# A change to a kernel

A Trainium2 kernel in raw Bass. Each change is traced through the code before it is run; then its result is given, and at the end why.

## The inputs

From the reference program:

~~~python
D_MODEL = 1024
BATCH = 1
SEQ = 512
DEPTH = 1
HEAD_DIM = 64
Q_BLOCK = 128
NSA_Q_HEADS = 8
NSA_KV_GROUPS = 2
NSA_HPG = NSA_Q_HEADS // NSA_KV_GROUPS
CMP_BLOCK = 32
CMP_STRIDE = 16
CMP_HIDDEN = 4 * HEAD_DIM
SLC_BLOCK = 64
N_SELECT = 16
N_LOCAL_FORCED = 2
WIN = 512
DIL_PATTERNS = ((128, 1), (512, 4), (2048, 16))
DIL_HPG = 4
DIL_HEADS = DIL_HPG * len(DIL_PATTERNS)
REL_BUCKETS = 32
REL_MAX_DIST = 2048
N_HEADS_TOTAL = NSA_Q_HEADS + DIL_HEADS
D_FF = 2816
EPS = 1e-6
NEG = -1e30
BIG = 1e30
NSA_Q_W = NSA_Q_HEADS * HEAD_DIM
NSA_KV_W = NSA_KV_GROUPS * HEAD_DIM
DIL_W = DIL_HEADS * HEAD_DIM
PROJ_WIDTHS = (NSA_Q_W, NSA_KV_W, NSA_KV_W, NSA_KV_W, NSA_KV_W, NSA_KV_W, NSA_KV_W,
               3 * NSA_Q_HEADS, DIL_W, DIL_W, DIL_W, D_MODEL, D_MODEL)
PROJ_WIDTH = sum(PROJ_WIDTHS)
BRANCH_A_W = NSA_Q_W
BRANCH_B_W = DIL_HPG * HEAD_DIM
kernel_name = "hybrid_nsa_dilated_macaron_block"
_drawn_inputs = setup_inputs
def setup_inputs(seed: int = 0) -> dict:
    key = jax.random.key(seed)
    ks = jax.random.split(key, 24)
    def w(k, shape, fan_in):
        return jax.random.normal(k, shape, jnp.float32) * fan_in ** -0.5
    def gain(k):
        return 1.0 + 0.05 * jax.random.normal(k, (DEPTH, D_MODEL), jnp.float32)
    L = DEPTH
    return {
        "x": jax.random.normal(ks[0], (BATCH, SEQ, D_MODEL), jnp.float32),
        "ffn1_norm_pre": gain(ks[1]),
        "ffn1_w_gu": w(ks[2], (L, D_MODEL, 2 * D_FF), D_MODEL),
        "ffn1_w_down": w(ks[3], (L, D_FF, D_MODEL), D_FF),
        "ffn1_norm_post": gain(ks[4]),
        "mix_norm_pre": gain(ks[5]),
        "w_in": w(ks[6], (L, D_MODEL, PROJ_WIDTH), D_MODEL),
        "cmp_pos_k": 0.1 * jax.random.normal(ks[7], (L, CMP_BLOCK, HEAD_DIM), jnp.float32),
        "cmp_w1_k": w(ks[8], (L, CMP_BLOCK * HEAD_DIM, CMP_HIDDEN), CMP_BLOCK * HEAD_DIM),
        "cmp_w2_k": w(ks[9], (L, CMP_HIDDEN, HEAD_DIM), CMP_HIDDEN),
        "cmp_pos_v": 0.1 * jax.random.normal(ks[10], (L, CMP_BLOCK, HEAD_DIM), jnp.float32),
        "cmp_w1_v": w(ks[11], (L, CMP_BLOCK * HEAD_DIM, CMP_HIDDEN), CMP_BLOCK * HEAD_DIM),
        "cmp_w2_v": w(ks[12], (L, CMP_HIDDEN, HEAD_DIM), CMP_HIDDEN),
        "w_branch_nsa": w(ks[13], (L, BRANCH_A_W, D_MODEL), BRANCH_A_W),
        "w_branch_dil": w(ks[14], (L, BRANCH_B_W, D_MODEL), BRANCH_B_W),
        "w_out": w(ks[15], (L, D_MODEL, D_MODEL), D_MODEL),
        "mix_norm_post": gain(ks[16]),
        "ffn2_norm_pre": gain(ks[17]),
        "ffn2_w_gu": w(ks[18], (L, D_MODEL, 2 * D_FF), D_MODEL),
        "ffn2_w_down": w(ks[19], (L, D_FF, D_MODEL), D_FF),
        "ffn2_norm_post": gain(ks[20]),
        "rel_bias": 0.1 * jax.random.normal(ks[21], (REL_BUCKETS, N_HEADS_TOTAL), jnp.float32),
    }
def setup_inputs(seed=0):
    import zlib
    import numpy as np
    out = dict(_drawn_inputs(seed))
    spreads = {}
    factors = {'cmp_pos_k': 5.941, 'ffn2_norm_post': 3.745}
    for name, (base, spread) in spreads.items():
        noise = np.random.default_rng([zlib.crc32(name.encode()), seed]).standard_normal(out[name].shape)
        drawn = base * np.exp(spread * noise) if base else spread * noise
        out[name] = __import__('jax').numpy.asarray(drawn.astype(out[name].dtype))
    for name, factor in factors.items():
        out[name] = (out[name] * factor).astype(out[name].dtype)
    return out
~~~

## The kernel

This version passes the check below. Parts that the changes do not touch are left out, as marked.

~~~python
import math
import concourse.bass as bass
import numpy as np
from concourse import mybir
F32 = mybir.dt.float32
F32R = mybir.dt.float32r
ALU = mybir.AluOpType
ACT = mybir.ActivationFunctionType
AX_X = mybir.AxisListType.X
P = 128
S, D, F = 512, 1024, 2816
NT = S // P
KD = D // P
KF = F // P
HD = 64
NSA_H, NSA_G, HPG = 8, 2, 4
DIL_H, SLOTS = 12, 4
CB, CS = 32, 16
NCMP = (S - CB) // CS + 1
CPAD = 32
BUCKETS, MAX_DIST = 32, 2048
EPS = 1e-6
SCALE = HD ** -0.5
MASKED = 1e30
BIGGEST = 3e38
QN = 0
KCMP, VCMP, KSLC, VSLC, KWIN, VWIN = (NSA_H * HD + i * NSA_G * HD for i in range(6))
GN = NSA_H * HD + 6 * NSA_G * HD
QD = GN + 3 * NSA_H
KDL = QD + DIL_H * HD
VDL = KDL + DIL_H * HD
GA = VDL + DIL_H * HD
GB = GA + D
DIL_KEYS = 2 * P
NSA_W = 640
CMP_W = 1024
D0_W = 384
D12_W = 256
NSA_AT, CMP_AT = 0, NSA_W
# ... lines 40 to 42 left out
TAB_W = D2_AT + D12_W
assert TAB_W == 5 * S
BIAS_PARTS = ((0, 1), (2, 3, 4))
BIAS_BANKS = (4, 5, 6, 4, 5)
CMP_ZERO = CB - 1 + CS * (CPAD - 1)
W = 2048
UP, DOWN = KF, KF // 2
FFN1 = 0
PROJ = FFN1 + UP + DOWN
NPROJ, NV, NCOMP = 10, 4, 4
MIX = PROJ + NPROJ
GATE = MIX + NV + NCOMP
NGATE = 8
BDIL = GATE + NGATE
BNSA = BDIL + 1
OUT = BNSA + 2
FFN2 = OUT + 4
STEPS = FFN2 + UP + DOWN
PAIR_PROJ = UP
PAIR_GATE = PAIR_PROJ + NV
PAIR_FFN2 = PAIR_GATE + NGATE
def bucket(d):
    d = np.maximum(d, 0)
    exact = BUCKETS // 2
    large = exact + (np.log(np.maximum(d, exact).astype(np.float32) / np.float32(exact))
                     / np.float32(math.log(MAX_DIST / exact)) * (BUCKETS - exact)).astype(np.int32)
    return np.where(d < exact, d, np.minimum(large, BUCKETS - 1))
# ... lines 70 to 103 left out
def place(row):
    kind, _, t, _ = row
    return (t // 2 * 2 if t % 2 else 4 + t // 2) + (kind == "w") * (1 if t % 2 else 2)
def layer_kernel(nc, x, g1_pre, w1_gu, w1_down, g1_post, gm_pre, w_in, pos_k, cw1_k, cw2_k,
                 pos_v, cw1_v, cw2_v, w_bn, w_bd, w_out, gm_post, g2_pre, w2_gu, w2_down, g2_post,
                 rel, onehot, out):
    DIL, CMP, NSA = units()
    NDU, NNU = len(DIL), len(NSA)
    N0 = NDU + NT
    K = 1024
    ARENA = 207 * K
    base = (nc.sbuf_base + 31) // 32 * 32
    nc.alloc_sbuf_tensor("arena", [P, ARENA], mybir.dt.uint8)
    def at(name, offset, shape, dt=F32):
        return nc.alloc_sbuf_tensor_at(name, [P] + shape, dt, offset=base + offset)
    xres = at("xres", 0, [KD, S])
# ... lines 120 to 124 left out
    R = 96 * K
    Y = R + 88 * K
    SM = Y + 16 * K
    hT_hi = at("hT_hi", R, [KF * S], F32R)
    hT_lo = at("hT_lo", R + 44 * K, [KF * S], F32R)
    ysb = at("ysb", Y, [KD, S])
# ... lines 131 to 136 left out
    x_sq = at("x_sq", R + 28 * K, [KD, S])
    onehot_sb = at("onehot_sb", R + 56 * K, [TAB_W])
    bias_vec = at("bias_vec", R + 68 * K, [TAB_W])
    o_tok = at("o_tok", R, [NT, D])
    qn = at("qn", R, [4, S])
    kv4 = at("kv4", R + 8 * K, [4, S])
    qd = at("qd", R + 16 * K, [6, S])
# ... lines 144 to 188 left out
    def small(name, shape, dt=F32):
        t = at(name, o[0], shape, dt)
        o[0] += (4 * int(np.prod(shape)) + 31) // 32 * 32
        assert o[0] <= ARENA
        return t
    sq = small("sq", [S])
    acc = small("acc", [S])
# ... lines 196 to 198 left out
    ident = small("ident", [P])
    ones = small("ones", [P])
    eps = small("eps", [1])
    gains = small("gains", [6, KD])
    sd = small("sd", [NT])
    rstd = small("rstd", [NT])
# ... lines 205 to 215 left out
    ps = nc.alloc_psum_tensor("ps", [P, 8, S], F32)
    vec_dram = nc.dram_tensor("bias_by_distance", [20, TAB_W], F32, kind="Internal").ap()
    rep_n = nc.dram_tensor("bias_rows_sparse", [P, NSA_H, NSA_W], F32, kind="Internal").ap()
    rep_d0 = nc.dram_tensor("bias_rows_dense", [P, SLOTS, D0_W], F32, kind="Internal").ap()
    rep_d1 = nc.dram_tensor("bias_rows_strided4", [P, SLOTS, D12_W], F32, kind="Internal").ap()
    rep_d2 = nc.dram_tensor("bias_rows_strided16", [P, SLOTS, D12_W], F32, kind="Internal").ap()
    rep_c = nc.dram_tensor("bias_rows_compressed", [CPAD, NSA_H, CMP_W], F32, kind="Internal").ap()
    st_dram = nc.dram_tensor("dilated_stats", [S, 16], F32, kind="Internal").ap()
    c_dram = nc.dram_tensor("dilated_weights", [S, 8], F32, kind="Internal").ap()
    sem = lambda name: nc.alloc_semaphore(name)
    raw_loaded = [sem("raw_loaded0"), sem("raw_loaded1")]
    hi_half, g1_loaded = sem("hi_half"), sem("g1_loaded")
    g_scaled, up_scaled, x_summed = sem("g_scaled"), sem("up_scaled"), sem("x_summed")
    hi_ready, lo_ready, w_used = sem("hi_ready"), sem("lo_ready"), sem("w_used")
    x_loaded = [sem(f"x_loaded{t}") for t in range(NT)]
    small_loaded, gains_loaded, x_sums = sem("small_loaded"), sem("gains_loaded"), sem("x_sums")
# ... lines 232 to 236 left out
    y_done, y_squared, y_summed = sem("y_done"), sem("y_squared"), sem("y_summed")
    ss_done, sd_ready, rstd_ready, rb_ready = sem("ss_done"), sem("sd_ready"), sem("rstd_ready"), sem("rb_ready")
    x_scaled, x_new, x_new_pool, x_squared = sem("x_scaled"), sem("x_new"), sem("x_new_pool"), sem("x_squared")
    xhi_ready, xlo_ready, gates_scaled, gn_scaled, rstd_s_done = (
        sem("xhi_ready"), sem("xlo_ready"), sem("gates_scaled"), sem("gn_scaled"), sem("rstd_s_done"))
    rstd_s_ready = sem("rstd_s_ready")
    oT_done, o_copied, out_stored = sem("oT_done"), sem("o_copied"), sem("out_stored")
    biases_loaded, bias_n_loaded, cmp_loaded = sem("biases_loaded"), sem("bias_n_loaded"), sem("cmp_loaded")
    wg_loaded, wg_hi_ready, wg_lo_ready = sem("wg_loaded"), sem("wg_hi_ready"), sem("wg_lo_ready")
    gn_done, gates_ready = sem("gn_done"), sem("gates_ready")
# ... lines 247 to 268 left out
    MODES = ((0, 0), (0, 1), (1, 0))
# ... lines 270 to 272 left out
    def stat_dil(row):
        _, j, t, _ = row
        g, slot = j // SLOTS, j % SLOTS
        if g == 0:
            return st_0[:, t, 0, slot:slot + 1], st_0[:, t, 1, slot:slot + 1]
        return (st_p[:, t, 2 * (g - 1), slot:slot + 1], st_p[:, t, 2 * (g - 1) + 1, slot:slot + 1])
    def stat_nsa(turn):
        def of(row):
            i = 8 * (turn % 2) + place(row)
            return stat_m[:, i:i + 1], stat_d[:, i:i + 1]
        return of
    def stats_of(u):
        return stat_dil if u < NDU else stat_nsa((u - N0) // 5)
    def paired_views(dst, c):
        out = []
        for h in range(2):
            to = dst[:, c % 2, :].rearrange("p (k h g d) -> p k h g d", h=2, g=2, d=HD)[:, :, h]
            of = ring_raw[:, c % 2, :].rearrange("p (k g h d) -> p k g h d", h=2, g=2, d=HD)[:, :, :, h]
            out.append((to, of))
        return out
    def y_event(p, m):
        if p == 1:
            return (w_used, OUT + m // 2 + 1) if m % 2 else (y_done, KD - 1 + m // 2 + 1)
        first, end = (0, PROJ) if p == 0 else (KD - 1 + 4, STEPS)
        return (y_done, first + m + 1) if m < KD - 1 else (w_used, end)
    def xlo_event(r, m):
        return xlo_ready, KD * r + m + 1
    def x_event(r, m):
        if r in (1, 2):
            return x_new_pool, KD * (r - 1) + m + 1
        if r and m % 2:
            return x_new_pool, 2 * KD + m // 2 + 1
        return x_new, (m + 1 if r == 0 else KD + m // 2 + 1)
    def square_of(p, m):
        return acc if m == 0 else sq if m % 2 else sq_mix if p == 1 else sq_ffn
    def b_event(m):
        return (b_done, m + 1) if m < KD - 1 else (w_used, BDIL + 1)
    def a_event(m):
        return (a_done, m + 1 - m // 4) if m % 4 < 3 else (w_used, BNSA + m // 4 + 1)
    ALL = DIL + CMP + NSA
    NU = len(ALL)
    block = nc.Block()
    with block:
        @block.sync
        def _(sp):
            for t in range(NT):
                sp.dma_start(x_tok[:, t, :], x[t * P:t * P + P, :]).then_inc(x_loaded[t], 16)
            def load(i, c, first, second):
                if not (isinstance(i, int) and 2 * i + c < 2):
                    sp.wait_ge(lo_ready, 2 * i + (c - 1))
                for dst, src in (first, second):
                    sp.dma_start(dst, src).then_inc(raw_loaded[c % 2], 16)
            def view(c, inner):
                return ring_raw[:, c % 2, :].rearrange("p (k c) -> p k c", c=inner)
            def load_up(w_gu, base, i, u):
                v = view(base + u, 256)
                load(i, base + u,
                     (v[:, :, 0:P], by_k(w_gu[:, bass.ds(i * (2 * P) + u * P, P)])),
                     (v[:, :, P:256], by_k(w_gu[:, bass.ds(i * (2 * P) + (u * P + F), P)])))
            def load_down(w_down, base, i, u):
                v = view(base + u, D)
                load(i, base + u, (v[:, 0, :], w_down[bass.ds(i * (4 * P) + 2 * u * P, P), :]),
                     (v[:, 1, :], w_down[bass.ds(i * (4 * P) + (2 * u + 1) * P, P), :]))
            def load_cols(n, w, c0):
                v = view(n, 256)
                src = by_k(w[:, c0:c0 + 256])
                load(0, n, (v[:, 0:4, :], src[:, 0:4, :]), (v[:, 4:8, :], src[:, 4:8, :]))
            def load_two(n, w, c0, c1):
                v = view(n, 256)
                load(0, n, (v[:, :, 0:P], by_k(w[:, c0:c0 + P])), (v[:, :, P:256], by_k(w[:, c1:c1 + P])))
            def load_ffn(w_gu, w_down, base):
                for u in range(2):
                    load_up(w_gu, base, 0, u)
                with sp.Fori(1, UP // 2) as i:
                    for u in range(2):
                        load_up(w_gu, base, i, u)
                load_down(w_down, base + UP, 0, 0)
                with sp.Fori(0, (DOWN - 1) // 2) as i:
                    for u in range(1, 3):
                        load_down(w_down, base + UP, i, u)
# ... lines 353 to 374 left out
            for i in range(4):
                load_cols(OUT + i, w_out, 256 * i)
            load_ffn(w2_gu, w2_down, FFN2)
            for i in range(4):
                sp.wait_ge(o_copied, 2 * i + 2)
                sp.dma_start(out[:, 256 * i:256 * i + 256].rearrange("(t p) d -> p t d", p=P),
                             o_tok[:, :, 256 * i:256 * i + 256]).then_inc(out_stored, 16)
            sp.wait_ge(out_stored, 64)
        @block.gpsimd
        def _(pool):
            pool.memset(ident[:, :], 0.0).then_inc(consts, 1)
            pool.memset(ones[:, :], 1.0).then_inc(consts, 1)
            pool.memset(eps[:, :], EPS).then_inc(consts, 1)
# ... lines 388 to 393 left out
            pool.dma_start(tab[0:BUCKETS, :], rel).then_inc(small_loaded, 16)
            pool.dma_start(onehot_sb[0:BUCKETS + 1, :], onehot).then_inc(small_loaded, 16)
            def add_y(r):
                for m in range(1, KD, 2) if r == 3 else range(KD):
                    pool.wait_ge(x_scaled, KD * (r - 1) + m + 1)
                    pool.tensor_tensor(xres[:, m, :], xres[:, m, :], ysb[:, m, :], ALU.add).then_inc(x_new_pool, 1)
            def sum_squares(r):
                for m in range(1, KD):
                    pool.wait_ge(x_squared, KD * (r - 1) + m + 1)
                    if m > 1:
                        pool.wait_ge(x_summed, (KD - 1) * (r - 1) + m - 1)
                    pool.tensor_tensor(acc[:, :], x_sq[:, 0, :] if m == 1 else acc[:, :], x_sq[:, m, :],
                                       ALU.add).then_inc(x_summed, 1)
            pool.wait_ge(vec_copied, 5)
            pool.dma_start(vec_dram, bias_vec[0:20, :]).then_inc(vec_stored, 16)
# ... lines 409 to 416 left out
            def spread(rows, step, first, width):
                n, heads, w = rows.shape
                return bass.AP(tensor=rows.tensor, offset=first, ap=[[heads * w - step, n], [w, heads], [1, width]])
# ... lines 420 to 455 left out
            for g in range(3):
                for r in range(4):
                    c = e_n[:, 0, r, :] if g == 0 else c_p[:, r, g - 1, :]
                    pool.tensor_tensor(o_dil[:, g, r, :, :], o_dil[:, g, r, :, :],
                                       c.unsqueeze(2).broadcast_to([P, SLOTS, HD]), ALU.mult).then_inc(odil_scaled, 1)
            add_y(2)
            sum_squares(2)
            add_y(3)
        @block.scalar
        def _(act):
            def hi(i, c, paired=False):
                act.wait_ge(raw_loaded[c % 2], 32 * i + 32 * (c // 2 + 1))
                if not (isinstance(i, int) and 2 * i + c < 2):
                    act.wait_ge(w_used, 2 * i + (c - 1))
                for dst, src in paired_views(ring_hi, c) if paired else [(ring_hi[:, c % 2, :], ring_raw[:, c % 2, :])]:
                    e = act.activation(dst, src, ACT.Copy)
                e.then_inc(hi_ready, 1)
            def hi_halves(n):
                act.wait_ge(raw_loaded[n % 2], 32 * (n // 2 + 1))
                act.wait_ge(w_used, n - 1)
                for half, done in ((slice(0, W // 2), hi_half), (slice(W // 2, W), hi_ready)):
                    act.activation(ring_hi[:, n % 2, half], ring_raw[:, n % 2, half], ACT.Copy).then_inc(done, 1)
            def root(i):
                act.wait_ge(ss_done, i)
                act.activation(sd[:, :], ps[:, 4 if i % 2 else 6, 0:S:P], ACT.Sqrt, scale=1.0 / D,
                               bias=eps[:, :]).then_inc(sd_ready, 1)
            def warm_root():
                act.wait_ge(consts, 6)
                act.activation(warm[:, :], eps[:, :], ACT.Sqrt, scale=1.0 / D, bias=eps[:, :])
            def round_x(r, g, chunks=range(KD)):
                for m in chunks:
                    act.wait_ge(*x_event(r, m))
                    act.activation(xn_hi[:, m, :], xres[:, m, :], ACT.Copy, scale=gains[:, g, m:m + 1]).then_inc(xhi_ready, 1)
                    if r:
                        act.activation(x_sq[:, m, :], xres[:, m, :], ACT.Square).then_inc(x_squared, 1)
            def take_y(p, m):
                if m == 0:
                    warm_root()
                act.wait_ge(*y_event(p, m))
                if m >= 3:
                    act.wait_ge(y_summed, 7 * p + m - 2)
                act.activation(square_of(p, m)[:, :], ps[:, m, :], ACT.Square).then_inc(y_squared, 1)
                act.activation(ysb[:, m, :], ps[:, m, :], ACT.Copy)
            def ffn(base, pair0, h0, p):
                def up(i, u):
                    act.wait_ge(g_scaled, 2 * i + (h0 + u + 1))
                    act.activation(silu_g[:, u, :], silu_g[:, u, :], ACT.Silu).then_inc(act_read, 1)
                    if not (isinstance(i, int) and 2 * i + u == 0):
                        hi(i, base + u + 2)
                    act.wait_ge(h_ready, 2 * i + (h0 + u + 1))
                    act.activation(hT_hi[:, bass.ds(i * (2 * S) + u * S, S)], h_f32[:, u, :], ACT.Copy).then_inc(hhi_ready, 1)
                hi(0, base + 2)
                if p:
                    root(4)
                for u in range(2):
                    up(0, u)
                    for c in BIAS_PARTS[u] if p == 0 else ():
                        act.wait_ge(vec_mm, c + 1)
                        act.activation(bias_vec[0:20, c * S:c * S + S], ps[0:20, BIAS_BANKS[c], :], ACT.Copy,
                                       scale=-1.0).then_inc(vec_copied, 1)
                with act.Fori(1, UP // 2) as i:
                    for u in range(2):
                        up(i, u)
                n = base + UP + 2
                hi(0, n)
                with act.Fori(0, (DOWN - 3) // 2) as i:
                    for u in range(1, 3):
                        hi(i, n + u)
                if p == 0:
                    hi(0, PROJ, paired=True)
                for m in range(KD):
                    take_y(p, m)
                root(2 * p + 1)
# ... lines 529 to 592 left out
            def take_o(u):
                act.wait_ge(pv_done, u + 1)
                _, j, r0, _ = ALL[u][0]
                rows = len(ALL[u])
                act.activation(o_dil[:, j // SLOTS, r0:r0 + rows, j % SLOTS, :],
                               heads2(ps[:, 5 + u % 2, 0:HD * rows]), ACT.Copy).then_inc(o_read, 1)
# ... lines 599 to 609 left out
            for i in range(NGATE):
# ... lines 611 to 615 left out
                if i == 4:
                    for c in range(2):
                        act.wait_ge(yd_summed, 3 * (c + 1))
                        act.activation(yd_hi[:, c, :], yd[:, c, :], ACT.Copy).then_inc(ydhi_ready, 1)
                if i == 6:
                    for c in range(4):
                        act.wait_ge(ynT_done, c + 1)
                        act.activation(yn_hi[:, c, :], ps[:, 4 + c, :], ACT.Copy).then_inc(ynhi_ready, 1)
            hi(0, BDIL + 2)
            for i in range(2):
                for m in range(4 * i, 4 * i + 4):
                    act.wait_ge(merged, m + 1)
                    act.activation(xn_hi[:, m, :], mrg[:, m % 2, 1, :], ACT.Copy).then_inc(mhi_ready, 1)
                hi(0, BNSA + i + 2)
            for i in range(4):
# ... lines 631 to 635 left out
            hi(0, FFN2 + 1)
            round_x(2, 4)
            ffn(FFN2, PAIR_FFN2, UP, 2)
            for m in range(KD):
                act.wait_ge(oT_done, m + 1)
                act.activation(o_tok[:, :, m * P:m * P + P], ps[:, m % 4, :].rearrange("p (t c) -> p t c", c=P),
                               ACT.Copy).then_inc(o_copied, 1)
        @block.vector
        def _(dve):
            chained = [0]
            def chain(instruction):
                chained[0] += 1
                instruction.then_inc(dve_chain, 1)
                dve.wait_ge(dve_chain, chained[0])
            def lo(i, c, paired=False):
                dve.wait_ge(hi_ready, 2 * i + (c + 1))
                whole = [(ring_lo[:, c % 2, :], ring_raw[:, c % 2, :])]
                rounded = [ring_hi[:, c % 2, :]]
                if paired:
                    whole, rounded = paired_views(ring_lo, c), [dst for dst, _ in paired_views(ring_hi, c)]
                for (dst, src), r in zip(whole, rounded):
                    e = dve.tensor_tensor(dst, src, f32(r), ALU.subtract)
                e.then_inc(lo_ready, 1)
            def lo_halves(n, count):
                for half, ready, at in ((slice(0, W // 2), hi_half, count), (slice(W // 2, W), hi_ready, n + 1)):
                    dve.wait_ge(ready, at)
                    e = dve.tensor_tensor(ring_lo[:, n % 2, half], ring_raw[:, n % 2, half], f32(ring_hi[:, n % 2, half]), ALU.subtract)
                e.then_inc(lo_ready, 1)
            def invert(i):
                dve.wait_ge(sd_ready, i + 1)
                dve.reciprocal(rstd[:, :], sd[:, :]).then_inc(rstd_ready, 1)
                dve.wait_ge(rb_ready, i + 1)
            def lo_x(r, g, m):
                dve.wait_ge(xhi_ready, KD * r + m + 1)
                dve.scalar_tensor_tensor(out=xn_lo[:, m, :], in0=xres[:, m, :], scalar=gains[:, g, m:m + 1],
                                         in1=f32(xn_hi[:, m, :]), op0=ALU.mult, op1=ALU.subtract).then_inc(xlo_ready, 1)
            def sum_y(p, m):
                dve.wait_ge(y_squared, KD * p + m + 1)
                if m >= 2:
                    dve.wait_ge(y_summed, 7 * p + m - 1)
                dve.tensor_tensor(acc[:, :], acc[:, :], square_of(p, m)[:, :], ALU.add).then_inc(y_summed, 1)
            def add_y(p, g, then=None):
                invert(2 * p + 1)
                for m in range(KD + 1):
                    if m < KD:
                        dve.scalar_tensor_tensor(out=ysb[:, m, :], in0=ysb[:, m, :], scalar=gains[:, g, m:m + 1],
                                                 in1=ps[:, 5, :], op0=ALU.mult, op1=ALU.mult).then_inc(x_scaled, 1)
                    if p == 2 and m % 2:
                        dve.wait_ge(x_scaled, KD * p + m)
                        dve.tensor_tensor(xres[:, m - 1, :], xres[:, m - 1, :], ysb[:, m - 1, :],
                                          ALU.add).then_inc(x_new, 1)
                    if then and m >= 2:
                        then(m - 2)
                if then:
                    then(KD - 1)
            def ffn(base, pair0, h0, p, g):
                def up(i, u):
                    first = isinstance(i, int) and 2 * i + u < 2
                    slot = (base + u) % 2
                    dve.wait_ge(w_used, 2 * i + (base + u + 1))
                    if not first:
                        dve.wait_ge(h_ready, 2 * i + (h0 + u - 1))
                        dve.wait_ge(hhi_ready, 2 * i + (h0 + u - 1))
                        dve.wait_ge(hlo_ready, 2 * i + (h0 + u - 1))
                    dve.tensor_tensor(silu_g[:, u, :], ps[:, 2 * slot, :], rb[:, :], ALU.mult).then_inc(g_scaled, 1)
                    dve.tensor_tensor(h_f32[:, u, :], ps[:, 2 * slot + 1, :], rb[:, :], ALU.mult).then_inc(up_scaled, 1)
                    dve.wait_ge(act_read, 2 * i + (pair0 + u + 1))
                    dve.wait_ge(up_scaled, 2 * i + (h0 + u + 1))
                    dve.tensor_tensor(h_f32[:, u, :], silu_g[:, u, :], h_f32[:, u, :], ALU.mult).then_inc(h_ready, 1)
                    if not (first and u == 0):
                        lo(i, base + u + 2)
                    dve.wait_ge(hhi_ready, 2 * i + (h0 + u + 1))
                    at_j = bass.ds(i * (2 * S) + u * S, S)
                    dve.tensor_tensor(hT_lo[:, at_j], h_f32[:, u, :], f32(hT_hi[:, at_j]),
                                      ALU.subtract).then_inc(hlo_ready, 1)
                lo(0, base + 1)
                lo(0, base + 2)
                if p:
                    invert(4)
                else:
                    dve.wait_ge(rb_ready, 1)
                chain(dve.tensor_copy(rb[:, :], ps[:, 7, :]))
                for u in range(2):
                    up(0, u)
                if p == 0:
                    dve.wait_ge(vec_stored, 16)
                with dve.Fori(1, UP // 2) as i:
                    for u in range(2):
                        up(i, u)
                n = base + UP + 2
                lo(0, n)
                with dve.Fori(0, (DOWN - 3) // 2) as i:
                    for u in range(1, 3):
                        lo(i, n + u)
                if p == 0:
                    lo(0, PROJ, paired=True)
                for m in range(1, KD):
                    sum_y(p, m)
                add_y(p, g, (lambda m: lo_x(1, 2, m)) if p == 0 else None)
            dve.memset(tab[BUCKETS:BUCKETS + 1, :], -MASKED).then_inc(tab_ready, 1)
            dve.wait_ge(cT_gains, 1)
            dve.tensor_copy(gains[:, 0, :], ps[:, 5, 0:KD]).then_inc(gains_ready, 1)
            dve.wait_ge(gains_ready, 1)
            for m in range(KD):
                dve.wait_ge(xT_done, m + 1)
                dve.tensor_copy(xres[:, m, :], ps[:, m % 4, :]).then_inc(x_new, 1)
                if m >= 3:
                    lo_x(0, 0, m - 3)
                if m == 5:
                    lo(0, 0)
            for m in range(KD - 3, KD):
                lo_x(0, 0, m)
            dve.wait_ge(sd_ready, 1)
            dve.reciprocal(rstd[:, :], sd[:, :]).then_inc(rstd_ready, 1)
            dve.wait_ge(cT_gains, 2)
            chain(dve.tensor_copy(gains[:, 1:6, :].rearrange("p a b -> p (a b)"), ps[:, 6, KD:6 * KD]))
# ... lines 752 to 762 left out
            chain(dve.tensor_copy(rb[:, :], ps[:, 7, :]))
            def take(dst, n, scale, strided):
                for c in range(2):
                    to, of, by = dst[:, c, :], ps[:, 2 * (n % 2) + c, :], rb[:, :]
                    if strided:
                        to = to.rearrange("p (r l) -> p l r", r=4)
                        of, by = of.rearrange("p (l r) -> p l r", r=4), by.rearrange("p (l r) -> p l r", r=4)
                    e = dve.scalar_tensor_tensor(out=to, in0=of, scalar=scale, in1=by, op0=ALU.mult, op1=ALU.mult)
                e.then_inc(dve_read, 1)
# ... lines 772 to 839 left out
            def bias_of(row):
                kind, h, t, keys = row
                if kind == "d0":
                    return bias_d0[:, h, DIL_KEYS - P * len(keys):DIL_KEYS]
                if kind == "d12":
                    return bias_d12[:, h - SLOTS, :]
                return bias_n[:, h, S - P * len(keys):S]
# ... lines 847 to 867 left out
            def take_pT(u):
                dve.wait_ge(pT_done, u + 1)
                if u >= 2:
                    dve.wait_ge(pv_done, u - 1)
                w = P * sum(len(row[3]) for row in ALL[u])
                dve.tensor_copy(pT_sb[:, u % 2, 0:w], ps[:, 3 + u % 2, 0:w]).then_inc(pT_ready, 1)
# ... lines 874 to 876 left out
            def cmp_sums(t):
                u = NDU + t
                dve.wait_ge(p_ready, u + 1)
                chain(dve.tensor_reduce(den_c[:, :], by_head(p_sb[:, u % 2, 0:256]), AX_X, ALU.add))
            def cmp_factors(t):
                chain(dve.reciprocal(den_c[:, :], den_c[:, :]))
                chain(dve.tensor_tensor(f_c[:, t, :], den_c[:, :], gates[:, t, :, 0], ALU.mult))
                if t == 0:
                    chain(dve.tensor_scalar(f_c[:, t, :], f_c[:, t, :], valid[:, :], None, ALU.mult))
            def cmp_out(t):
                dve.wait_ge(pv_done, NDU + t + 1)
                dve.tensor_tensor(y_nsa[:, t, :, :], heads2(ps[:, 7 - t % 2, :]), spread_head(f_c[:, t, :], HD),
                                  ALU.mult).then_inc(yc_ready, 1)
# ... lines 890 to 911 left out
            def dil_weights():
                dve.wait_ge(stats_loaded, 16)
                st = lambda g, k: st_0[:, :, k, :] if g == 0 else st_n[:, :, 2 * (g - 1) + k, :]
                chain(dve.tensor_tensor(w_n[:, :, :], st(0, 0), st(1, 0), ALU.min))
                chain(dve.tensor_tensor(w_n[:, :, :], w_n[:, :, :], st(2, 0), ALU.min))
                for g in range(3):
                    e = dve.tensor_tensor(e_n[:, g, :, :], st(g, 0), w_n[:, :, :], ALU.subtract)
                e.then_inc(e_in, 1)
            def dil_norm():
                st = lambda g, k: st_0[:, :, k, :] if g == 0 else st_n[:, :, 2 * (g - 1) + k, :]
                dve.wait_ge(e_ready, 1)
                chain(dve.tensor_tensor(w_n[:, :, :], e_n[:, 0, :, :], st(0, 1), ALU.mult))
                for g in (1, 2):
                    chain(dve.tensor_tensor(st(g, 1), e_n[:, g, :, :], st(g, 1), ALU.mult))
                    chain(dve.tensor_tensor(w_n[:, :, :], w_n[:, :, :], st(g, 1), ALU.add))
                chain(dve.reciprocal(w_n[:, :, :], w_n[:, :, :]))
                for g in (1, 2):
                    dve.tensor_tensor(c_n[:, :, g - 1, :], e_n[:, g, :, :], w_n[:, :, :], ALU.mult)
                dve.tensor_tensor(e_n[:, 0, :, :], e_n[:, 0, :, :], w_n[:, :, :], ALU.mult).then_inc(c_ready, 1)
# ... lines 931 to 989 left out
            for m in range(KD):
# ... lines 991 to 993 left out
                dve.wait_ge(*b_event(m))
                dve.tensor_tensor(sig[:, KD + m, :], sig[:, KD + m, :], ps[:, 4 + m % 4, :], ALU.mult).then_inc(b_gated, 1)
            lo(0, BDIL + 2)
            for m in range(KD):
                dve.wait_ge(*a_event(m))
                if m == 0:
                    dve.wait_ge(b_gated, KD)
                dve.tensor_tensor(mrg[:, m % 2, 0, :], sig[:, m, :], ps[:, m % 4, :], ALU.mult).then_inc(a_gated, 1)
                dve.wait_ge(a_gated, m + 1)
                dve.tensor_tensor(mrg[:, m % 2, 1, :], mrg[:, m % 2, 0, :], sig[:, KD + m, :], ALU.add).then_inc(merged, 1)
                for done in ([m - 1] if m else []) + ([m] if m == KD - 1 else []):
                    dve.wait_ge(mhi_ready, done + 1)
# ... lines 1006 to 1014 left out
                    lo(0, OUT + i + 2)
            add_y(1, 3, lambda m: lo_x(2, 4, m))
            ffn(FFN2, PAIR_FFN2, UP, 2, 5)
        @block.tensor
        def _(pe):
            def part(kind, slot, k0, width):
                return ring[kind][:, slot, k0:k0 + width]
            def cols_step(slot, norm=None, between={}):
                for k in range(KD):
                    if k in between:
                        between[k]()
                    if norm is not None:
                        pe.wait_ge(*xlo_event(norm, k))
                    for c in range(2):
                        for i, (a, b) in enumerate(MODES):
                            e = pe.matmul(ps[:, 2 * slot + c, :], part(a, slot, k * 256 + c * P, P), xn[b][:, k, :],
                                          start=(k == 0 and i == 0), stop=(k == KD - 1 and i == 2))
                e.then_inc(w_used, 1)
            def keep_warm(n, bank):
                for _ in range(n):
                    pe.matmul(ps[:, bank, 0:P], ident[:, :], ident[:, :], start=True, stop=True)
            def column_sums(bank, src, first, last):
                for t in range(NT):
                    e = pe.matmul(ps[:, bank, t * P:t * P + P], src[:, t * P:t * P + P], ones[:, :],
                                  start=(first and t == 0), stop=last, skip_group_check=True)
                return e
            def spread_rstd(i, bank, warm):
                keep_warm(warm, 6 if i == 0 else 3)
                pe.wait_ge(rstd_ready, i + 1)
                for t in range(NT):
                    e = pe.matmul(ps[:, bank, t * P:t * P + P], rstd[:, t:t + 1].broadcast_to([P, P]), ident[:, :],
                                  start=True, stop=True)
                e.then_inc(rb_ready, 1)
            def transpose_gains():
                pe.wait_ge(gains_loaded, 112)
                pe.transpose(ps[:, 6, 0:80], gains_row[0:80, :], ident[0:80, 0:80]).then_inc(cT_gains, 1)
            def sum_x(r):
                pe.wait_ge(x_summed, (KD - 1) * r)
                column_sums(6, acc[:, :], True, True).then_inc(ss_done, 1)
            def norm_y(p):
                pe.wait_ge(y_summed, 7 * p + 7)
                column_sums(4, acc[:, :], True, True).then_inc(ss_done, 1)
                spread_rstd(2 * p + 1, 5, 3)
                keep_warm(8, 3)
            def ffn(base, pair0, h0, p, norm):
                def up(i, u):
                    pe.wait_ge(lo_ready, 2 * i + (base + u + 1))
                    if not (isinstance(i, int) and 2 * i + u < 2):
                        pe.wait_ge(up_scaled, 2 * i + (h0 + u - 1))
                    first = isinstance(i, int) and i == 0
                    cols_step((base + u) % 2, norm if first and u == 0 else None,
                              {4: lambda: sum_x(2), 6: lambda: spread_rstd(4, 7, 0)} if first and u == 1 and p else
                              {4: transpose_gains, 7: lambda: spread_rstd(0, 7, 0)} if first and u == 0 and not p else {})
                def down(i, u, order=range(KD), start=False, stop=False):
                    n0 = base + UP + u
                    pe.wait_ge(lo_ready, 2 * i + (n0 + 1))
                    for m in order:
                        if start and m == 0:
                            pe.wait_ge(up_scaled, h0 + UP)
                        for kk in range(2):
                            at_k = bass.ds(i * (4 * S) + (2 * u + kk) * S, S)
                            for q, (a, b) in enumerate(MODES):
                                e = pe.matmul(ps[:, m, :], part(a, n0 % 2, kk * D + m * P, P), hT[b][:, at_k],
                                              start=(start and kk == 0 and q == 0), stop=(stop and kk == 1 and q == 2),
                                              skip_group_check=True)
                        if stop and m < KD - 1:
                            e.then_inc(y_done, 1)
                    e.then_inc(w_used, 1)
                for u in range(2):
                    up(0, u)
                    if p == 0:
                        pe.wait_ge(small_loaded, 32)
                        pe.wait_ge(tab_ready, 1)
                        for c in BIAS_PARTS[u]:
                            if c >= 3:
                                pe.wait_ge(vec_copied, c - 2)
                            pe.matmul(ps[0:20, BIAS_BANKS[c], :], tab[0:BUCKETS + 1, :], onehot_sb[0:BUCKETS + 1, c * S:c * S + S],
                                      start=True, stop=True).then_inc(vec_mm, 1)
                with pe.Fori(1, UP // 2) as i:
                    for u in range(2):
                        up(i, u)
                pe.wait_ge(hlo_ready, h0 + UP - 2)
                if p == 0:
                    pe.wait_ge(vec_copied, 5)
                down(0, 0, order=(4, 5, 6, 7, 0, 1, 2, 3), start=True)
                with pe.Fori(0, (DOWN - 3) // 2) as i:
                    for u in range(1, 3):
                        down(i, u)
                down(0, DOWN - 2)
                pe.wait_ge(hlo_ready, h0 + UP)
                down(0, DOWN - 1, stop=True)
                norm_y(p)
            pe.wait_ge(consts, 6)
            keep_warm(14, 6)
            pe.wait_ge(g1_loaded, 16)
            pe.transpose(ps[:, 5, 0:KD], gains_row[0:KD, :], ident[0:KD, 0:KD]).then_inc(cT_gains, 1)
            for m in range(KD):
                if m >= 4:
                    pe.wait_ge(x_new, m - 3)
                for t in range(NT):
                    if m == 0:
# ... lines 1116 to 1120 left out
            def proj(i, u):
                pe.wait_ge(lo_ready, 2 * i + (PROJ + u + 1))
                first = isinstance(i, int) and i == 0
                if not first:
                    pe.wait_ge(dve_read, 2 * i + (u - 1))
                cols_step((PROJ + u) % 2, 1 if first and u == 0 else None,
                          {4: lambda: sum_x(1), 6: lambda: spread_rstd(2, 7, 0)} if first and u else {})
# ... lines 1128 to 1187 left out
            def widen(row):
                kind, h, t, _ = row
                if (kind, t) == ("w", 0) or h == DIL_H - 1:
                    return 0, 0
                return (HD, 0) if (kind, t) == ("w", 2) else (0, HD)
# ... lines 1193 to 1230 left out
            def transposes(u):
                pe.wait_ge(p_ready, u + 1)
                if u >= 2:
                    pe.wait_ge(pT_ready, u - 1)
                n = sum(len(row[3]) for row in ALL[u])
                for x in range(n):
                    e = pe.transpose(ps[:, 3 + u % 2, x * P:x * P + P], p_sb[:, u % 2, x * P:x * P + P], ident[:, :])
                e.then_inc(pT_done, 1)
# ... lines 1239 to 1291 left out
            def gate_pair(i):
                for u in range(2):
                    pe.wait_ge(lo_ready, 2 * i + (GATE + u + 1))
                    pe.wait_ge(act_read, 2 * i + (PAIR_GATE + u - 1))
                    cols_step((GATE + u) % 2)
# ... lines 1297 to 1356 left out
                        e.then_inc(w_used if c else y_done, 1)
            norm_y(1)
            ffn(FFN2, PAIR_FFN2, UP, 2, 2)
            for m in range(KD):
                pe.wait_ge(*x_event(3, m))
                if m >= 4:
                    pe.wait_ge(o_copied, m - 3)
                for t in range(NT):
                    e = pe.transpose(ps[:, m % 4, t * P:t * P + P], xres[:, m, t * P:t * P + P], ident[:, :])
                e.then_inc(oT_done, 1)
INPUTS = ["x", "ffn1_norm_pre", "ffn1_w_gu", "ffn1_w_down", "ffn1_norm_post", "mix_norm_pre", "w_in",
          "cmp_pos_k", "cmp_w1_k", "cmp_w2_k", "cmp_pos_v", "cmp_w1_v", "cmp_w2_v",
          "w_branch_nsa", "w_branch_dil", "w_out", "mix_norm_post",
          "ffn2_norm_pre", "ffn2_w_gu", "ffn2_w_down", "ffn2_norm_post", "rel_bias"]
def kernel(**inputs):
# ... lines 1372 to 1381 left out
    for name, a in arrays.items():
        args.append(nc.dram_tensor(name, a.shape, mybir.dt.from_np(a.dtype), kind="ExternalInput").ap())
    args.append(nc.dram_tensor("out", (S, D), F32, kind="ExternalOutput").ap())
# ... lines 1385 to 1388 left out
~~~

## The check

Each version is built for the chip and then run in the instruction-level simulator with its race detector on. The run must end, and the outputs must be finite and agree with the reference within bounds. A version can fail by a data race, a semaphore race, a deadlock, NaN or inf, wrong values, a read of memory that it has not written, or a refusal by the build. The simulator fills memory that was never written with NaN and refuses most reads of bytes that still belong to an earlier tile. The race detector takes semaphore waits and drains, with what follows from them, as order. Queue order serves between TensorE's matmuls and transposes, except in the row-tile case below; on another engine it does not order a compute instruction's write after an earlier compute instruction's read, whatever the distance. It also counts as data races, when nothing orders them, two engines on one PSUM bank and 32-partition quadrant, reads included; two matmuls from different row tiles of one tiling mode into one bank and quadrant; and two Pool instructions in which different Q7 cores both read or both write the same 16 partitions, the cores being counted from each operand's start partition. A wait on an engine's compute instruction covers its earlier compute instructions. Most reads of SBUF or PSUM bytes last written under another tensor's name are refused, padding included.

## Change 1, to the kernel above

~~~diff
--- before.py
+++ after.py
@@ -137,6 +137,8 @@
     x_sq = at("x_sq", R + 28 * K, [KD, S])
     onehot_sb = at("onehot_sb", R + 56 * K, [TAB_W])
     bias_vec = at("bias_vec", R + 68 * K, [TAB_W])
+    x_fin = [at("x_fin0", Y + 8 * K, [NT, D // 2]), at("x_fin1", 0, [NT, D // 2])]
+    y_gained = at("y_gained", 16 * K, [KD, S])
     o_tok = at("o_tok", R, [NT, D])
     qn = at("qn", R, [4, S])
     kv4 = at("kv4", R + 8 * K, [4, S])
@@ -225,6 +227,7 @@
     sem = lambda name: nc.alloc_semaphore(name)
     raw_loaded = [sem("raw_loaded0"), sem("raw_loaded1")]
     hi_half, g1_loaded = sem("hi_half"), sem("g1_loaded")
+    xfT_done, xf_copied, y_copied, o_ready = sem("xfT_done"), sem("xf_copied"), sem("y_copied"), sem("o_ready")
     g_scaled, up_scaled, x_summed = sem("g_scaled"), sem("up_scaled"), sem("x_summed")
     hi_ready, lo_ready, w_used = sem("hi_ready"), sem("lo_ready"), sem("w_used")
     x_loaded = [sem(f"x_loaded{t}") for t in range(NT)]
@@ -240,7 +243,7 @@
     xhi_ready, xlo_ready, gates_scaled, gn_scaled, rstd_s_done = (
         sem("xhi_ready"), sem("xlo_ready"), sem("gates_scaled"), sem("gn_scaled"), sem("rstd_s_done"))
     rstd_s_ready = sem("rstd_s_ready")
-    oT_done, o_copied, out_stored = sem("oT_done"), sem("o_copied"), sem("out_stored")
+    oT_done, out_stored = sem("oT_done"), sem("out_stored")
     biases_loaded, bias_n_loaded, cmp_loaded = sem("biases_loaded"), sem("bias_n_loaded"), sem("cmp_loaded")
     wg_loaded, wg_hi_ready, wg_lo_ready = sem("wg_loaded"), sem("wg_hi_ready"), sem("wg_lo_ready")
     gn_done, gates_ready = sem("gn_done"), sem("gates_ready")
@@ -295,14 +298,13 @@
             return (w_used, OUT + m // 2 + 1) if m % 2 else (y_done, KD - 1 + m // 2 + 1)
         first, end = (0, PROJ) if p == 0 else (KD - 1 + 4, STEPS)
         return (y_done, first + m + 1) if m < KD - 1 else (w_used, end)
+    FIN = (((0, 4), (1, 5), (2, 6)), ((3, 7), (4, 4), (5, 5), (6, 6), (7, 7)))
     def xlo_event(r, m):
         return xlo_ready, KD * r + m + 1
     def x_event(r, m):
         if r in (1, 2):
             return x_new_pool, KD * (r - 1) + m + 1
-        if r and m % 2:
-            return x_new_pool, 2 * KD + m // 2 + 1
-        return x_new, (m + 1 if r == 0 else KD + m // 2 + 1)
+        return x_new, m + 1
     def square_of(p, m):
         return acc if m == 0 else sq if m % 2 else sq_mix if p == 1 else sq_ffn
     def b_event(m):
@@ -375,11 +377,11 @@
             for i in range(4):
                 load_cols(OUT + i, w_out, 256 * i)
             load_ffn(w2_gu, w2_down, FFN2)
-            for i in range(4):
-                sp.wait_ge(o_copied, 2 * i + 2)
-                sp.dma_start(out[:, 256 * i:256 * i + 256].rearrange("(t p) d -> p t d", p=P),
-                             o_tok[:, :, 256 * i:256 * i + 256]).then_inc(out_stored, 16)
-            sp.wait_ge(out_stored, 64)
+            for j in range(2 * NT):
+                t, cols = j % NT, slice(j // NT * S, j // NT * S + S)
+                sp.wait_ge(o_ready, j + 1)
+                sp.dma_start(out[t * P:t * P + P, cols], o_tok[:, t, cols]).then_inc(out_stored, 16)
+            sp.wait_ge(out_stored, 16 * 2 * NT)
         @block.gpsimd
         def _(pool):
             pool.memset(ident[:, :], 0.0).then_inc(consts, 1)
@@ -394,7 +396,7 @@
             pool.dma_start(tab[0:BUCKETS, :], rel).then_inc(small_loaded, 16)
             pool.dma_start(onehot_sb[0:BUCKETS + 1, :], onehot).then_inc(small_loaded, 16)
             def add_y(r):
-                for m in range(1, KD, 2) if r == 3 else range(KD):
+                for m in range(KD):
                     pool.wait_ge(x_scaled, KD * (r - 1) + m + 1)
                     pool.tensor_tensor(xres[:, m, :], xres[:, m, :], ysb[:, m, :], ALU.add).then_inc(x_new_pool, 1)
             def sum_squares(r):
@@ -460,7 +462,6 @@
                                        c.unsqueeze(2).broadcast_to([P, SLOTS, HD]), ALU.mult).then_inc(odil_scaled, 1)
             add_y(2)
             sum_squares(2)
-            add_y(3)
         @block.scalar
         def _(act):
             def hi(i, c, paired=False):
@@ -477,7 +478,7 @@
                     act.activation(ring_hi[:, n % 2, half], ring_raw[:, n % 2, half], ACT.Copy).then_inc(done, 1)
             def root(i):
                 act.wait_ge(ss_done, i)
-                act.activation(sd[:, :], ps[:, 4 if i % 2 else 6, 0:S:P], ACT.Sqrt, scale=1.0 / D,
+                act.activation(sd[:, :], ps[:, 7 if i == 5 else 4 if i % 2 else 6, 0:S:P], ACT.Sqrt, scale=1.0 / D,
                                bias=eps[:, :]).then_inc(sd_ready, 1)
             def warm_root():
                 act.wait_ge(consts, 6)
@@ -495,15 +496,26 @@
                 if m >= 3:
                     act.wait_ge(y_summed, 7 * p + m - 2)
                 act.activation(square_of(p, m)[:, :], ps[:, m, :], ACT.Square).then_inc(y_squared, 1)
-                act.activation(ysb[:, m, :], ps[:, m, :], ACT.Copy)
+                if p == 2:
+                    act.activation(y_gained[:, m, :], ps[:, m, :], ACT.Copy, scale=gains[:, 5, m:m + 1]).then_inc(y_copied, 1)
+                else:
+                    act.activation(ysb[:, m, :], ps[:, m, :], ACT.Copy)
+            def copy_x(part):
+                for j, bank in FIN[part]:
+                    act.wait_ge(xfT_done, j + 1)
+                    act.activation(x_fin[j // NT][:, j % NT, :], ps[:, bank, :], ACT.Copy).then_inc(xf_copied, 1)
             def ffn(base, pair0, h0, p):
                 def up(i, u):
                     act.wait_ge(g_scaled, 2 * i + (h0 + u + 1))
                     act.activation(silu_g[:, u, :], silu_g[:, u, :], ACT.Silu).then_inc(act_read, 1)
+                    if p == 2 and isinstance(i, int) and u == 1:
+                        copy_x(1)
                     if not (isinstance(i, int) and 2 * i + u == 0):
                         hi(i, base + u + 2)
                     act.wait_ge(h_ready, 2 * i + (h0 + u + 1))
                     act.activation(hT_hi[:, bass.ds(i * (2 * S) + u * S, S)], h_f32[:, u, :], ACT.Copy).then_inc(hhi_ready, 1)
+                if p:
+                    copy_x(0)
                 hi(0, base + 2)
                 if p:
                     root(4)
@@ -636,10 +648,6 @@
             hi(0, FFN2 + 1)
             round_x(2, 4)
             ffn(FFN2, PAIR_FFN2, UP, 2)
-            for m in range(KD):
-                act.wait_ge(oT_done, m + 1)
-                act.activation(o_tok[:, :, m * P:m * P + P], ps[:, m % 4, :].rearrange("p (t c) -> p t c", c=P),
-                               ACT.Copy).then_inc(o_copied, 1)
         @block.vector
         def _(dve):
             chained = [0]
@@ -674,20 +682,15 @@
                 if m >= 2:
                     dve.wait_ge(y_summed, 7 * p + m - 1)
                 dve.tensor_tensor(acc[:, :], acc[:, :], square_of(p, m)[:, :], ALU.add).then_inc(y_summed, 1)
-            def add_y(p, g, then=None):
+            def add_y(p, g, then):
                 invert(2 * p + 1)
                 for m in range(KD + 1):
                     if m < KD:
                         dve.scalar_tensor_tensor(out=ysb[:, m, :], in0=ysb[:, m, :], scalar=gains[:, g, m:m + 1],
                                                  in1=ps[:, 5, :], op0=ALU.mult, op1=ALU.mult).then_inc(x_scaled, 1)
-                    if p == 2 and m % 2:
-                        dve.wait_ge(x_scaled, KD * p + m)
-                        dve.tensor_tensor(xres[:, m - 1, :], xres[:, m - 1, :], ysb[:, m - 1, :],
-                                          ALU.add).then_inc(x_new, 1)
-                    if then and m >= 2:
+                    if m >= 2:
                         then(m - 2)
-                if then:
-                    then(KD - 1)
+                then(KD - 1)
             def ffn(base, pair0, h0, p, g):
                 def up(i, u):
                     first = isinstance(i, int) and 2 * i + u < 2
@@ -731,7 +734,8 @@
                     lo(0, PROJ, paired=True)
                 for m in range(1, KD):
                     sum_y(p, m)
-                add_y(p, g, (lambda m: lo_x(1, 2, m)) if p == 0 else None)
+                if p == 0:
+                    add_y(p, g, lambda m: lo_x(1, 2, m))
             dve.memset(tab[BUCKETS:BUCKETS + 1, :], -MASKED).then_inc(tab_ready, 1)
             dve.wait_ge(cT_gains, 1)
             dve.tensor_copy(gains[:, 0, :], ps[:, 5, 0:KD]).then_inc(gains_ready, 1)
@@ -1015,6 +1019,13 @@
                     lo(0, OUT + i + 2)
             add_y(1, 3, lambda m: lo_x(2, 4, m))
             ffn(FFN2, PAIR_FFN2, UP, 2, 5)
+            dve.wait_ge(sd_ready, 6)
+            chain(dve.reciprocal(rstd[:, :], sd[:, :]))
+            for j in range(2 * NT):
+                half, t = j // NT, j % NT
+                dve.wait_ge(oT_done, j + 1)
+                dve.scalar_tensor_tensor(out=o_tok[:, t, half * S:half * S + S], in0=ps[:, j, :], scalar=rstd[:, t:t + 1],
+                                         in1=x_fin[half][:, t, :], op0=ALU.mult, op1=ALU.add).then_inc(o_ready, 1)
         @block.tensor
         def _(pe):
             def part(kind, slot, k0, width):
@@ -1082,6 +1093,16 @@
                     e.then_inc(w_used, 1)
                 for u in range(2):
                     up(0, u)
+                    if p == 2:
+                        if u:
+                            pe.wait_ge(up_scaled, h0 + 1)
+                        for j, bank in FIN[u]:
+                            if j >= 4:
+                                pe.wait_ge(xf_copied, j - 3)
+                            for c in range(4):
+                                e = pe.transpose(ps[:, bank, c * P:c * P + P],
+                                                 xres[:, j // NT * 4 + c, j % NT * P:j % NT * P + P], ident[:, :])
+                            e.then_inc(xfT_done, 1)
                     if p == 0:
                         pe.wait_ge(small_loaded, 32)
                         pe.wait_ge(tab_ready, 1)
@@ -1103,7 +1124,8 @@
                 down(0, DOWN - 2)
                 pe.wait_ge(hlo_ready, h0 + UP)
                 down(0, DOWN - 1, stop=True)
-                norm_y(p)
+                if p == 0:
+                    norm_y(p)
             pe.wait_ge(consts, 6)
             keep_warm(14, 6)
             pe.wait_ge(g1_loaded, 16)
@@ -1357,13 +1379,20 @@
                         e.then_inc(w_used if c else y_done, 1)
             norm_y(1)
             ffn(FFN2, PAIR_FFN2, UP, 2, 2)
-            for m in range(KD):
-                pe.wait_ge(*x_event(3, m))
-                if m >= 4:
-                    pe.wait_ge(o_copied, m - 3)
-                for t in range(NT):
-                    e = pe.transpose(ps[:, m % 4, t * P:t * P + P], xres[:, m, t * P:t * P + P], ident[:, :])
+            def y_by_token(j):
+                for c in range(4):
+                    e = pe.transpose(ps[:, j, c * P:c * P + P], y_gained[:, j // NT * 4 + c, j % NT * P:j % NT * P + P], ident[:, :])
                 e.then_inc(oT_done, 1)
+            pe.wait_ge(y_copied, 4)
+            for j in range(NT):
+                y_by_token(j)
+            pe.wait_ge(y_copied, KD)
+            pe.wait_ge(y_summed, 7 * 3)
+            column_sums(7, acc[:, :], True, True).then_inc(ss_done, 1)
+            for j in range(NT, 2 * NT - 1):
+                y_by_token(j)
+            pe.wait_ge(sd_ready, 6)
+            y_by_token(2 * NT - 1)
 INPUTS = ["x", "ffn1_norm_pre", "ffn1_w_gu", "ffn1_w_down", "ffn1_norm_post", "mix_norm_pre", "w_in",
           "cmp_pos_k", "cmp_w1_k", "cmp_w2_k", "cmp_pos_v", "cmp_w1_v", "cmp_w2_v",
           "w_branch_nsa", "w_branch_dil", "w_out", "mix_norm_post",
~~~

### Trace

1. Hunks in order.
- `x_fin` is two 8 KiB tiles, at `Y + 8 * K` and at 0. `y_gained` is 16 KiB at `16 * K`.
- New semaphores: `xfT_done`, `xf_copied`, `y_copied`, `o_ready`. `o_copied` is removed.
- `FIN` lists (j, bank): 0→4, 1→5, 2→6, then 3→7, 4→4, 5→5, 6→6, 7→7. `x_event` loses its r = 3 arm.
- Sync: eight stores of `o_tok`, each gated on `o_ready`.
- Pool: `add_y(3)` is removed.
- ACT: `root(5)` reads bank 7. `take_y(2, m)` writes `y_gained`. `copy_x` reads banks 4 to 7 and writes `x_fin`. The tail copies are removed.
- DVE: `add_y` runs for p = 0, 1 only. A new tail makes `o_tok` from `ps[:, j, :]`, `rstd` and `x_fin`.
- PE: `xres` is transposed after `up(0, 0)` and after `up(0, 1)` for p = 2. `norm_y` runs for p = 0 only inside `ffn`. A new tail transposes `y_gained`.

2. `x_fin0` covers bytes Y+8K to Y+16K, which are `ysb` chunks 4 to 7. Does Pool still read them? ACT writes after `act.wait_ge(xfT_done, j + 1)`. PE reaches that increment after `up(0, 0)`, whose `cols_step` ran `pe.wait_ge(*xlo_event(norm, k))` with norm 2 for k = 0..7. Each `lo_x(2, 4, m)` waits on `xhi_ready`, and ACT's `round_x(2, 4)` waited on `x_new_pool` at KD+m+1, the Pool add that read `ysb`. That order holds, and it also makes `xres` final before the transposes.

3. `x_fin1` covers `xres` chunks 0 to 3. Its first write is j = 4, after `xfT_done` ≥ 5. Transposes 0 to 3, the ones that read chunks 0 to 3, come earlier on PE; j = 4..7 read chunks 4 to 7. ACT's own earlier Square reads reach PE through `x_squared`, `x_summed` 14 and `sum_x(2)`, all ahead of the second group. DVE's reads come through `xlo_ready`. This closes.

4. `y_gained` at 16K: the layout lines there are left out, so the tenant of 16K to 32K is not named. Sizes agree with `xn_hi` following `xres`. ACT's first write waits for `y_done`, after the last `up` matmuls on PE, so an `xn_hi` tenant would be finished with. Each chunk is written whole under its new name before PE reads it.

5. The first transpose group, p = 2, u = 0:
`for j, bank in FIN[u]: ... e = pe.transpose(ps[:, bank, ...]` writes banks 4, 5, 6, with no `xf_copied` wait since j < 4. Earlier uses: bank 5 was read by `add_y(1)` on DVE, ended by the chain in step 2; bank 4 was read by `root(3)`, which precedes that `add_y`. Bank 6's earlier uses come before `root(3)` too. The writes are ordered after these.

6. Who next writes bank 6? The loop goes on to `up(0, 1)`, with `{4: lambda: sum_x(2), 6: lambda: spread_rstd(4, 7, 0)}`. At k = 4, `sum_x(2)` does `pe.wait_ge(x_summed, (KD - 1) * r)`, a wait for 14, and then `column_sums(6, acc[:, :], True, True)`. That writes all 128 partitions of bank 6, columns t*128 to t*128+127 for t = 0..3, so the whole of transpose j = 2 is overwritten.
ACT reads that transpose in `copy_x(0)`: `act.activation(x_fin[0][:, 2, :], ps[:, 6, :], ACT.Copy).then_inc(xf_copied, 1)`. Does PE know this read has ended?

7. Each PE wait between transpose j = 2 and the column sums, by value:
- `pe.wait_ge(lo_ready, 2 * i + (base + u + 1))` asks for FFN2+2. DVE gives that in `lo(0, base + 1)`, which needs `hi_ready` FFN2+2. ACT raises it in `hi(0, FFN2 + 1)`, printed before `round_x(2, 4)` and so before `copy_x(0)`.
- The `up_scaled` wait is skipped, since 2*0+1 < 2.
- `cols_step` for u = 1 gets norm None, so there are no `xlo` waits at k = 0..3.
- `x_summed` 14 comes from Pool's `sum_squares(2)`, whose last input is `x_squared` 16. ACT raises that in `round_x(2, 4)`, again before `copy_x(0)`.
None of these follows the copy of j = 2. The first wait that does is `rstd_ready` 5 at k = 6: `root(4)` comes after `copy_x(0)` and `hi(0, base + 2)`. That is two k steps after the column sums.

8. Could `xf_copied` close it elsewhere? Its only wait is `if j >= 4: pe.wait_ge(xf_copied, j - 3)`, in the second group after `up(0, 1)`. For j = 6 that asks for 3, protecting the reuse of bank 6 by transpose 6 and not by `sum_x(2)`. So TensorE's write and ScalarE's read of bank 6 are unordered in all four quadrants. Time usually keeps them apart: 24 matmuls run at k = 0..3 while ACT makes three copies. That is no order, and the check takes only waits and drains, with what follows from them. The Trainium skill's PSUM page says such accesses must be guarded by bank × quadrant, since the hardware neither arbitrates nor stalls.

9. The remaining banks of the second group: j = 3 into bank 7 follows `up_scaled` h0+1, after DVE's `rb` copy from bank 7. j = 4, 5, 7 wait for copies 1, 2, 4. j = 6 follows `root(4)`'s read of bank 6 through `rstd_ready` 5. The down phase starts on banks 4 to 7 after `hlo_ready` h0+UP-2, which is past `copy_x(1)` on ACT. These close.

10. Deadlock around the copies: `copy_x(0)` needs `up(0, 0)` only, whose weights are already split. `copy_x(1)` needs `up(0, 1)` and `up_scaled` h0+1, both given before DVE asks for the second `h_ready`. For j = 4 the needed copy 1 is in `copy_x(0)`. No cycle appears.

11. The tail: transposes 0 to 3 wait for `y_copied` 4, so ACT has left banks 0 to 3. `column_sums(7, ...)` waits for `y_copied` 8 and `y_summed` 21. `ss_done` reaches 5 (two `norm_y`, two `sum_x`, this one), matching `root(5)`. Transpose 7 waits for `sd_ready` 6, after `root(5)` read bank 7. DVE reads one PSUM tensor and one SBUF tensor per instruction, which is legal. `o_tok` overlays `hT_hi`; its PE readers precede `oT_done`, and DVE's own reads precede through `hlo_ready`. Stores wait for `o_ready` j+1, and 16*8 = 128 ends the queue.

12. Weighing: the only open place is bank 6 between transpose j = 2's copy on ACT and `sum_x(2)` on PE. It is unordered on every schedule under a detector that follows waits. Wrong values would need ACT to be late and are less likely to be met first. The unseen layout at 16K is a smaller doubt. The forecast is a data race on PSUM bank 6.

Verdict before the run: it fails with a data race (chance of passing: 7 in 100).

### Result

The version failed with a data race.

~~~text
PsumBankConflict: PSUM bank conflict (core 0): PE WRITE(ps) and the earlier Activation READ(ps) both use PSUM bank 6, partitions 0-31, and nothing orders them: the earlier instruction is Activation instruction #390 and engine PE is only synchronized with Activation instructions through #387.
Prior Instruction I-1298 : ACT Activation wait:S[xfT_done]>=3 out=[dt.float32@x_fin0_67_set+1024:[[2048, 128], [1, 512]]] in=[dt.float32@ps_set+3072:[[4096, 128], [1, 512]], 0, 1, 0] func=ActivationFunctionType.Copy  update:S[xf_copied]++1
Current Instruction I-5850 :  PE Matmult wait:S[x_summed]>=14 out=[dt.float32@ps_set+3072:[[4096, 128], [1, 128]]] in=[dt.float32@ones_124_set:[[128, 128], [1, 128]], dt.float32@acc_119_set:[[512, 128], [1, 128]]] start_tensor_calc=True stop_tensor_calc=True tile_size=(128, 128) tile_position=(0, 0) 
~~~

## Trying a fix

Steps 6 and 7 found this fault. Activation #390 is the j = 2 copy in `copy_x(0)`, waiting for `xfT_done` ≥ 3; the TensorE write is the first column sum of `sum_x(2)`, behind `x_summed` ≥ 14. TensorE knows ScalarE only through #387, so it needs `xf_copied` 3 there.

~~~diff
--- before.py
+++ after.py
@@ -1061,4 +1061,6 @@
                 pe.transpose(ps[:, 6, 0:80], gains_row[0:80, :], ident[0:80, 0:80]).then_inc(cT_gains, 1)
             def sum_x(r):
+                if r == 2:
+                    pe.wait_ge(xf_copied, len(FIN[0]))
                 pe.wait_ge(x_summed, (KD - 1) * r)
                 column_sums(6, acc[:, :], True, True).then_inc(ss_done, 1)
~~~

The third `xf_copied` increment is the bank 6 copy itself, so the column sums now follow that read. `copy_x(0)` needs only the three transposes after `up(0, 0)`, which precede this wait on TensorE, so no cycle forms. The fourth increment needs `xfT_done` 4, issued later. The other banks and the tail counts close on recounting. The remaining risk is a hidden fault around `y_gained`, whose earlier tenant is not printed. Chance of passing: 88 in 100.

The patched version passed the check.

The run confirms that ordering bank 6's read before `sum_x(2)` clears the fault and that `y_gained` at `16 * K` is accepted; the patched version was not run on a chip. The patch cures the fault with no more order than needed: the third `xf_copied` increment is the read itself. It gives up only the possible overlap with `copy_x(0)` of the column sums and of the k = 4 and 5 matmuls queued behind them. No other printed place needs the same mend.

## Why change 1 failed

The deciding rule is that two engines on one PSUM bank and quadrant need an order made by waits. It is in the check and on the Trainium skill's PSUM page. Before the change no printed line read bank 6 between `up(0, 0)` and those column sums.

That page says that an overlap raises `PSUM_COLLISION` and spoils the read, and a late copy would take column sums for x. A chip is therefore exposed too, though 24 matmuls stand between; not run.

The trace in hindsight. The forecast was right, in kind and in place. Steps 6 and 7 decided it and hold.

Recounted: 6 matmuls for each k, hence 24 before k = 4; `x_squared` 8 + 8 = 16; `x_summed` 7 * 2 = 14; five `ss_done` increments; stores 16 * 8 = 128.

Step 4 rested on left-out layout lines for the bytes at `16 * K`; the patched version keeps that placement and passes, so the check accepts it. The order that step 9 gives the second group and the tail of step 11 also stand unchanged in the patched version, and no second fault showed.

To carry over. When a change parks new data in a PSUM bank that a later helper on the producing engine reuses, check that some wait ahead of the helper's write, in the helper or before it, covers the new reader's instruction, since a wait met by that reader's earlier work leaves the overwrite unordered.
